# A change to a kernel

A Trainium2 kernel in raw Bass. Each change is traced through the code before it is run; then its result is given, and at the end why.

## The inputs

From the reference program:

~~~python
D_MODEL = 2048
BATCH = 1
SEQ = 256
DEPTH = 1
HEAD_DIM = 128
MIX_WIDTH = D_MODEL
A_WIDTH = MIX_WIDTH // 2
B_WIDTH = MIX_WIDTH - A_WIDTH
A_HEADS = A_WIDTH // HEAD_DIM
B_SUB_DIM = HEAD_DIM // 2
B_HEADS = B_WIDTH // (2 * B_SUB_DIM)
B_VDIM = 2 * B_SUB_DIM
IN_WIDTH = 3 * A_WIDTH + 3 * B_WIDTH
D_FF = 5632
ROPE_THETA = 500000.0
ROPE_FRACTION = 4
DILATED_PATTERNS = ((128, 1), (512, 4), (2048, 16))
Q_BLOCK = 128
EPS = 1e-6
kernel_name = "hybrid_dilated_diff_macaron_block"
_drawn_inputs = setup_inputs
def setup_inputs(seed: int = 0) -> dict:
    key = jax.random.key(seed)
    ks = jax.random.split(key, 20)
    f32 = jnp.float32
    def nrm(k, shape, scale):
        return jax.random.normal(k, shape, f32) * scale
    def gain(k, shape):
        return 1.0 + 0.02 * jax.random.normal(k, shape, f32)
    return {
        "x": jax.random.normal(ks[0], (BATCH, SEQ, D_MODEL), f32),
        "ffn1_norm": gain(ks[1], (DEPTH, D_MODEL)),
        "ffn1_w_in": nrm(ks[2], (DEPTH, D_MODEL, 2 * D_FF), D_MODEL ** -0.5),
        "ffn1_w_out": nrm(ks[3], (DEPTH, D_FF, D_MODEL), D_FF ** -0.5),
        "mix_norm": gain(ks[4], (DEPTH, D_MODEL)),
        "w_in": nrm(ks[5], (DEPTH, D_MODEL, IN_WIDTH), D_MODEL ** -0.5),
        "a_q_norm": gain(ks[6], (DEPTH, HEAD_DIM)),
        "a_k_norm": gain(ks[7], (DEPTH, HEAD_DIM)),
        "b_q_norm": gain(ks[8], (DEPTH, B_SUB_DIM)),
        "b_k_norm": gain(ks[9], (DEPTH, B_SUB_DIM)),
        "lambda_q1": nrm(ks[10], (DEPTH, B_SUB_DIM), 0.1),
        "lambda_k1": nrm(ks[11], (DEPTH, B_SUB_DIM), 0.1),
        "lambda_q2": nrm(ks[12], (DEPTH, B_SUB_DIM), 0.1),
        "lambda_k2": nrm(ks[13], (DEPTH, B_SUB_DIM), 0.1),
        "a_out_norm": gain(ks[14], (DEPTH, HEAD_DIM)),
        "b_out_norm": gain(ks[15], (DEPTH, B_VDIM)),
        "w_out": nrm(ks[16], (DEPTH, MIX_WIDTH, D_MODEL), MIX_WIDTH ** -0.5),
        "ffn2_norm": gain(ks[17], (DEPTH, D_MODEL)),
        "ffn2_w_in": nrm(ks[18], (DEPTH, D_MODEL, 2 * D_FF), D_MODEL ** -0.5),
        "ffn2_w_out": nrm(ks[19], (DEPTH, D_FF, D_MODEL), D_FF ** -0.5),
    }
def setup_inputs(seed=0):
    import zlib
    import numpy as np
    out = dict(_drawn_inputs(seed))
    spreads = {}
    factors = {'ffn1_norm': 4.724,
     'a_q_norm': 5.378,
     'a_k_norm': 5.477,
     'b_q_norm': 6.316,
     'b_k_norm': 5.483,
     'lambda_q1': 200.0,
     'a_out_norm': 99.676,
     'b_out_norm': 123.568,
     'ffn2_norm': 26.12,
     'lambda_q2': 59.568,
     'lambda_k2': 26.12}
    for name, (base, spread) in spreads.items():
        noise = np.random.default_rng([zlib.crc32(name.encode()), seed]).standard_normal(out[name].shape)
        drawn = base * np.exp(spread * noise) if base else spread * noise
        out[name] = __import__('jax').numpy.asarray(drawn.astype(out[name].dtype))
    for name, factor in factors.items():
        out[name] = (out[name] * factor).astype(out[name].dtype)
    return out
~~~

## The kernel

This version passes the check below. Parts that the changes do not touch are left out, as marked.

~~~python
from contextlib import ExitStack
import numpy as np
import concourse.bass as bass
from concourse import mybir
ALU = mybir.AluOpType
ACT = mybir.ActivationFunctionType
F32 = mybir.dt.float32
F32R = mybir.dt.float32r
I32 = mybir.dt.int32
AX_X = mybir.AxisListType.X
P = 128
SEQ = 256
TT = SEQ // P
D = 2048
FF = 5632
HD = 128
SUB = 64
NC = 512
KT = 4
KD = D // P
KF = FF // P
EPS = 1e-6
ROPE_THETA = 500000.0
PATTERNS = ((128, 1), (512, 4), (2048, 16))
SCALE_A = HD ** -0.5
SCALE_B = SUB ** -0.5
LAMBDA_INIT = 0.8 - 0.6 * float(np.exp(-0.3 * 0))
MASKED = -1e30
ROOT_MAGIC = 0x5F3759DF
RAW = 4
RING = 4
UK = 2
PARTS_D = [KT] * (KD // KT)
PARTS_F = [KT] * 8 + [3] * 4
assert sum(PARTS_F) == KF and len(PARTS_F) % RAW == 0
UNITS_D, UNITS_F = 2 * len(PARTS_D), 2 * len(PARTS_F)
FFN_ITERS = FF // NC
HEADS_C = NC // HD
GROUP_AT = (2, 3, 0, 1)
GROUPS = len(GROUP_AT)
IN_UNITS = 20
IN_LOOPS = FFN_ITERS - 1
IN_FIRST = 16
IN_PIECES = ((0, 0), (0, 1), (0, 2), (0, 3), (1, 3), (1, 0), (1, 1), (1, 2))
IN_FREED = (2, 4, 6, 11, 14, 16, 18, 20)
IN_RAW = ((0, 0, 2), (0, 2, 2), (1, 0, 2), (1, 2, 2), (2, 0, 2), (2, 2, 2),
# ... lines 47 to 49 left out
SUM_OF = {P5: 1, P7: 2, P6: 3, P4: 4}
assert len(IN_RAW) == IN_UNITS and IN_UNITS % RING == 0
B_GROUPS = 2
HEADS = GROUPS * HEADS_C
B_HEADS = B_GROUPS * HEADS_C
SEG = 3 * len(PARTS_D)
N_IN, N_OUT, N_QKV, N_PROJ = FFN_ITERS * 8, 4 * len(PARTS_F), GROUPS * SEG, 4 * len(PARTS_D)
PROJ_ORDER = [(c, j) for j in range(3) for c in (0, 1)] + [(2, 0), (2, 1), (2, 2), (0, 3), (1, 3), (2, 3)] + [(3, j) for j in range(4)]
PROJ_BANK = (0, 1, 2, 1)
PIECE = np.cumsum([0, N_IN, N_OUT, N_QKV, N_PROJ, N_IN, N_OUT]).tolist()
UNITS_IN = IN_FIRST + IN_LOOPS * IN_UNITS
UNIT = np.cumsum([0, UNITS_IN, 2 * N_OUT, 2 * N_QKV, 2 * N_PROJ, UNITS_IN, 2 * N_OUT]).tolist()
READS = np.cumsum([[0, 0, 0], [FFN_ITERS, 0, 0], [2, 2, 0], [6, 6, 0], [1, 2, 1], [FFN_ITERS, 0, 0], [2, 2, 0]], axis=0).tolist()
IN1, OUT1, QKV, PROJ, IN2, OUT2 = range(6)
ROWS = np.cumsum([0, 4, FFN_ITERS, 4, 4, 4, FFN_ITERS]).tolist()
R_NORM1, R_FFN1, R_NORMX, R_MIX, R_NORM2, R_FFN2 = range(6)
TAIL = (0, 1, 1, 1, 1, 1, 2, 1, 1, 1, 1, 1, 1, 1, 2)
assert len(TAIL) == SEG + 3 and sum(TAIL) <= 2 * PROJ_ORDER.index((0, 3))
assert sum(TAIL[:SEG - 1]) <= 2 * PROJ_ORDER.index((2, 0))
XG_TURN = {21: 0, 24: 1, 27: 2}
XG_UPDATE = {23: 0, 25: 1, 27: 2, 35: 3}
XG_SQUARE = {24: 0, 26: 1, 29: 2}
def shape_constants():
    q, k = np.arange(SEQ)[:, None], np.arange(SEQ)[None, :]
    held = sum(((k - q) % d == 0) & (abs(k - q) <= w // 2) for w, d in PATTERNS)
    mask = np.where(held > 0, np.log(np.maximum(held, 1)) / SCALE_A, MASKED).astype(np.float32)
    parts = [np.eye(P, dtype=np.float32), mask.reshape(TT, P, SEQ).transpose(1, 0, 2).reshape(P, -1)]
    for width in (HD, SUB):
        rd = width // 4
        inv = (np.float32(ROPE_THETA) ** (-np.arange(0, rd, 2, dtype=np.float32) / np.float32(rd))).astype(np.float32)
        ang = np.arange(SEQ, dtype=np.float32)[:, None] * inv[None, :]
        for f in (np.cos, np.sin):
            parts.append(f(ang).astype(np.float32).reshape(TT, P, rd // 2).transpose(1, 0, 2).reshape(P, -1))
    return np.ascontiguousarray(np.concatenate(parts, axis=1))
N_ROPE = 2 * TT * 16 + 2 * TT * 8
N_CONST = P + TT * SEQ + N_ROPE
def hybrid_layer_kernel(nc, x, ffn1_norm, ffn1_w_in, ffn1_w_out, mix_norm, w_in, a_q_norm, a_k_norm, b_q_norm,
                        b_k_norm, lambda_q1, lambda_k1, lambda_q2, lambda_k2, a_out_norm, b_out_norm, w_out,
                        ffn2_norm, ffn2_w_in, ffn2_w_out, consts, out):
    x_dram = x[0].rearrange("(t p) d -> p t d", p=P)
    out_dram = out[0].rearrange("(t p) d -> p t d", p=P)
    def tiled(w):
        return w[0].rearrange("(c p) n -> p c n", p=P)
    with ExitStack() as ctx:
        def sb(name, shape, dt=F32, stack=ctx):
            return stack.enter_context(nc.sbuf_tensor(name, shape, dt))
        def sem(name):
            return ctx.enter_context(nc.semaphore(name))
        cst = sb("cst", [P, P + N_ROPE])
        x_sb = sb("x_sb", [P, TT, D])
        rows = sb("rows", [P, 2, TT, NC])
        with ExitStack() as gained:
            gain_row = sb("gain_row", [P, D], F32, gained)
        s_hi = sb("s_hi", [P, 4, UK, P], F32R)
        s_lo = sb("s_lo", [P, 4, UK, P], F32R)
        h_hi = sb("h_hi", [P, KD, SEQ], F32R)
        h_lo = sb("h_lo", [P, KD, SEQ], F32R)
        w_raw = sb("w_raw", [P, RAW, KT, NC])
        w_hi = sb("w_hi", [P, RING, UK, NC], F32R)
        w_lo = sb("w_lo", [P, RING, UK, NC], F32R)
        gains = sb("gains", [P, 4 * HD + 2 * SUB])
        dump = sb("dump", [P, NC], mybir.dt.bfloat16)
        sumsq = sb("sumsq", [P, TT, 4])
        rstd = sb("rstd", [P, TT])
        lam = sb("lam", [P, 4])
        root = sb("root", [P, 104])
        with ExitStack() as hidden:
            act_hi = sb("act_hi", [P, KF, SEQ], F32R, hidden)
            act_lo = sb("act_lo", [P, KF, SEQ], F32R, hidden)
        with ExitStack() as attention:
            mix_hi = sb("mix_hi", [P, KD, SEQ], F32R, attention)
            mix_lo = sb("mix_lo", [P, KD, SEQ], F32R, attention)
            qkv = sb("qkv", [P, 2, 3, TT, NC], F32, attention)
            squares = sb("squares", [P, TT, NC], F32, attention)
            rot = sb("rot", [P, 4, P], F32, attention)
            masked = sb("masked", [P, TT, SEQ], F32, attention)
            mask = sb("mask", [P, TT, SEQ], F32, attention)
            probs = sb("probs", [P, 2, TT, SEQ], F32, attention)
            weights = sb("weights", [P, TT, SEQ], F32, attention)
            qk_t = sb("qk_t", [P, 2, SEQ], F32, attention)
            w_t = sb("w_t", [P, TT, SEQ], F32, attention)
            head_sq = sb("head_sq", [P, TT, HD], F32, attention)
            head_ss = sb("head_ss", [P, TT * HEADS_C], F32, attention)
            head_rstd = sb("head_rstd", [P, TT * HEADS_C], F32, attention)
            lam_in = sb("lam_in", [P, 4, SUB], F32, attention)
            lam_prod = sb("lam_prod", [P, 2, SUB], F32, attention)
            qk_ss = sb("qk_ss", [P, TT * 8], F32, attention)
            qk_rstd = sb("qk_rstd", [P, TT * 8], F32, attention)
            row_max = sb("row_max", [P, 4], F32, attention)
            neg_max = sb("neg_max", [P, 4], F32, attention)
            row_sum = sb("row_sum", [P, 4], F32, attention)
            row_inv = sb("row_inv", [P, 2, 4], F32, attention)
            neg_lam_inv = sb("neg_lam_inv", [P, 2], F32, attention)
        acc = [ctx.enter_context(nc.psum_tensor(f"acc{i}", [P, TT, NC], F32)) for i in range(2)]
        turn = [ctx.enter_context(nc.psum_tensor(f"turn{i}", [P, TT * NC], F32)) for i in range(2)]
        turn4 = [t[:, :].rearrange("p (k s) -> p k s", s=SEQ) for t in turn]
        qk_turn = turn[0][:, 0:NC].rearrange("p (a s) -> p a s", s=SEQ)
        head_acc = turn[0][:, 0:TT * HD].rearrange("p (t d) -> p t d", d=HD)
        w_turn = turn[0][:, NC:2 * NC].rearrange("p (a s) -> p a s", s=SEQ)
        score = turn[1][:, :].rearrange("p (c t s) -> p c t s", t=TT, s=SEQ)
        partial = [turn[1][:, i * NC:(i + 1) * NC] for i in range(2)]
        banks = acc + [turn[1][:, :].rearrange("p (t n) -> p t n", n=NC)]
        ident = cst[:, 0:P]
        at = P
        rope = []
        for half in (16, 8):
            table = cst[:, at:at + 2 * TT * half].rearrange("p (f t r) -> p f t r", f=2, t=TT)
            rope.append((table[:, 0], table[:, 1]))
            at += 2 * TT * half
        g_aq, g_ak, g_ao, g_bo = (gains[:, HD * i:HD * (i + 1)] for i in range(4))
        g_bq, g_bk = (gains[:, 4 * HD + SUB * i:4 * HD + SUB * (i + 1)] for i in range(2))
        x_landed = [sem(f"x_landed{c}") for c in range(4)]
        ident_landed = sem("ident_landed")
        const_landed = sem("const_landed")
        mask_landed = sem("mask_landed")
        gain_landed = sem("gain_landed")
        raw_landed = [sem(f"raw_landed{i}") for i in range(RAW)]
        hi_ready = sem("hi_ready")
        lo_ready = sem("lo_ready")
        units_used = sem("units_used")
        bank_free = [sem(f"bank_free{i}") for i in range(3)]
        rows_ready = sem("rows_ready")
        rows_turned = sem("rows_turned")
        turn_hi = sem("turn_hi")
        turn_split = sem("turn_split")
        x_squared = sem("x_squared")
        dve_chain = sem("dve_chain")
        pool_chain = sem("pool_chain")
        rstd_ready = sem("rstd_ready")
        half_copied = sem("half_copied")
        s_raw_ready = sem("s_raw_ready")
        s_hi_ready = sem("s_hi_ready")
        s_ready = sem("s_ready")
        sum_ready = sem("sum_ready")
        partial_copied = sem("partial_copied")
        partial_added = sem("partial_added")
        up_ready = sem("up_ready")
        gated = sem("gated")
        lam_sums = sem("lam_sums")
        lam_exps = sem("lam_exps")
        qk_squared = sem("qk_squared")
        qk_summed = sem("qk_summed")
        qk_scaled = sem("qk_scaled")
        qk_normed = sem("qk_normed")
        qk_turned = sem("qk_turned")
        qk_t_ready = sem("qk_t_ready")
        scored = sem("scored")
        max_ready = sem("max_ready")
        probs_ready = sem("probs_ready")
        weights_ready = sem("weights_ready")
        w_turned = sem("w_turned")
        w_t_ready = sem("w_t_ready")
        head_done = sem("head_done")
        head_moved = sem("head_moved")
        head_copied = sem("head_copied")
        stored = sem("stored")
        def place(stage, q):
            if stage == PROJ:
                return PROJ_BANK[q], PROJ_BANK[:q].count(PROJ_BANK[q])
            return q % 2, q // 2
        def wait_read(eng, stage, q):
            b, before = place(stage, q)
            eng.wait_ge(bank_free[b], READS[stage][b] + before + 1)
        def turned_at(s):
            u, phase = divmod(s, 3)
            return phase == 2 and (u == HEADS or u % HEADS_C == 1 and u > 1)
        def unit_k(parts, v):
            k0, count = sum(parts[:v // 2]), parts[v // 2]
            return (k0 + UK, count - UK) if v % 2 else (k0, UK)
        def tail():
            return [(SEG * (GROUPS - 1) + i, sum(TAIL[:i]), count) for i, count in enumerate(TAIL)]
        xg_at = [1, 0, 1, 0]
        block = ctx.enter_context(nc.Block())
        @block.sync
        def _(sp):
            def load(src, col, k0, count, slot, freed=None):
                if freed is not None:
                    sp.wait_ge(lo_ready, freed)
                sp.dma_start(w_raw[:, slot % RAW, 0:count, :],
                             src[:, k0:k0 + count, bass.ds(col, NC)]).then_inc(raw_landed[slot % RAW], 16)
            def load_chunk(src, col, parts, stage, p0, first=0):
                for j in range(first, len(parts)):
                    load(src, col, sum(parts[:j]), parts[j], j, 2 * (p0 + j - RAW + 1) + UNIT[stage])
            def load_first(src, s_in, first=0):
                for n in range(first, 2 * len(PARTS_D)):
                    load(src, n // len(PARTS_D) * FF, n % len(PARTS_D) * KT, KT, n, UNIT[s_in] + 2 * (n - RAW + 1))
            def load_in(src, s_in, i):
                base = UNIT[s_in] + IN_FIRST
                for n, (half, piece) in enumerate(IN_PIECES):
                    if n >= RAW:
                        freed = i * IN_UNITS + (base + IN_FREED[n - RAW])
                    else:
                        freed = i * IN_UNITS + (base - IN_UNITS + IN_FREED[n + RAW])
                    load(src, i * NC + (NC + half * FF), piece * KT, KT, n, freed)
            def ffn(w1, w2, s_in, s_out, gain):
                gate_up = tiled(w1)
                if s_in == IN2:
                    load_first(gate_up, s_in)
                with sp.Fori(0, IN_LOOPS) as i:
                    load_in(gate_up, s_in, i)
                down = tiled(w2)
                for j in range(RAW):
                    load(down, 0, sum(PARTS_F[:j]), PARTS_F[j], j, UNIT[s_out] - IN_UNITS + IN_FREED[j + RAW])
                if gain is not None:
                    sp.wait_ge(units_used, UNIT[s_out] - IN_UNITS + P7 + 1)
                    sp.dma_start(gain_row[:, :], gain.to_broadcast([P, D])).then_inc(gain_landed, 16)
                load_chunk(down, 0, PARTS_F, s_out, 0, RAW)
                with sp.Fori(1, 4) as n:
                    load_chunk(down, n * NC, PARTS_F, s_out, n * len(PARTS_F))
            gate_up1 = tiled(ffn1_w_in)
            for c in range(4):
                cols = slice(c * NC, (c + 1) * NC)
                sp.dma_start(x_sb[:, :, cols], x_dram[:, :, cols]).then_inc(x_landed[c], 16)
                sp.dma_start(gain_row[:, cols], ffn1_norm[:, cols].to_broadcast([P, NC])).then_inc(x_landed[c], 16)
                if c:
                    load(gate_up1, 0, KT * (c - 1), KT, c - 1)
            load(gate_up1, 0, KT * 3, KT, 3)
            sp.dma_start(cst[:, P:P + N_ROPE], consts[:, P + TT * SEQ:N_CONST]).then_inc(const_landed, 16)
            for gain, dst in ((a_q_norm, g_aq), (a_k_norm, g_ak), (a_out_norm, g_ao), (b_out_norm, g_bo),
                              (b_q_norm, g_bq), (b_k_norm, g_bk)):
                sp.dma_start(dst, gain.to_broadcast([P, gain.shape[1]])).then_inc(const_landed, 16)
            for n, vec in enumerate((lambda_q1, lambda_k1, lambda_q2, lambda_k2)):
                sp.dma_start(lam_in[:, n, :], vec.to_broadcast([P, SUB])).then_inc(const_landed, 16)
            load_first(gate_up1, IN1, RAW)
            ffn(ffn1_w_in, ffn1_w_out, IN1, OUT1, mix_norm)
            qkv_w = tiled(w_in)
            for g in range(GROUPS):
                base = (GROUP_AT[g] // 2) * 3 * (D // 2) + (GROUP_AT[g] % 2) * NC
                for kind in range(3):
                    load_chunk(qkv_w, base + kind * (D // 2), PARTS_D, QKV, SEG * g + 4 * kind)
                if g == 0:
                    sp.wait_ge(units_used, UNIT[QKV])
                    sp.dma_start(mask[:, :, :], consts[:, P:P + TT * SEQ]
                                 .rearrange("p (t s) -> p t s", t=TT)).then_inc(mask_landed, 16)
            sp.wait_ge(rows_ready, ROWS[R_MIX])
            sp.dma_start(gain_row[:, :], ffn2_norm.to_broadcast([P, D])).then_inc(gain_landed, 16)
            proj_w = tiled(w_out)
            for n, (c, j) in enumerate(PROJ_ORDER):
                load(proj_w, c * NC, GROUP_AT[j] * KT, KT, n, 2 * (n - RAW + 1) + UNIT[PROJ])
            ffn(ffn2_w_in, ffn2_w_out, IN2, OUT2, None)
            for c in range(4):
                wait_read(sp, OUT2, c)
                sp.dma_start(out_dram[:, :, c * NC:(c + 1) * NC],
                             x_sb[:, :, c * NC:(c + 1) * NC]).then_inc(stored, 16)
            sp.wait_ge(stored, 64)
        @block.tensor
        def _(pe):
            def unit(u, slot, k0, count, lhs, bank, first, last):
                pe.wait_ge(lo_ready, u + 1)
                for kk in range(count):
                    for t in range(TT):
                        hi, lo = (a[:, k0 + kk, t * P:(t + 1) * P] for a in lhs)
                        o = banks[bank][:, t, :]
                        nc.tensor.matmul(o, hi, w_hi[:, slot, kk, :], start=first and kk == 0, stop=False)
                        nc.tensor.matmul(o, hi, w_lo[:, slot, kk, :], start=False, stop=False)
                        mm = nc.tensor.matmul(o, lo, w_hi[:, slot, kk, :], start=False,
                                              stop=last and kk == count - 1)
                mm.then_inc(units_used, 1)
            def chunk(parts, u0, vs, lhs, bank, split=None):
                for v in vs:
                    if split is not None and v % 2 == 0:
                        pe.wait_ge(turn_split, split + v // 2 + 1)
                    k0, count = unit_k(parts, v)
                    unit(u0 + v, v % RING, k0, count, lhs, bank, v == 0, v == 2 * len(parts) - 1)
            def bank_wait(stage, b, uses):
                if not isinstance(uses, int) or READS[stage][b] + uses:
                    pe.wait_ge(bank_free[b], uses + READS[stage][b])
            def turn_rows(r, buf, split, pair=None):
                pair = buf if pair is None else pair
                pe.wait_ge(rows_ready, r + 1)
                if split is not None:
                    pe.wait_ge(turn_split, split)
                for k in range(4):
                    for t in range(TT):
                        mm = nc.tensor.transpose(turn4[pair][:, k, t * P:(t + 1) * P],
                                                 rows[:, buf, t, k * P:(k + 1) * P], ident)
                mm.then_inc(rows_turned, 1)
            h, act = (h_hi, h_lo), (act_hi, act_lo)
            def in_unit(u0, v, k0, count, bank, start, stop):
                unit(u0 + v, v % RING, k0, count, h, bank, start, stop)
            def form(u0, v, lhs, o, start, stop):
                pe.wait_ge(lo_ready, u0 + v + 1)
                hi, lo = lhs
                for kk in range(UK):
                    nc.tensor.matmul(o, hi[:, kk, :], w_hi[:, v % RING, kk, :], start=start and kk == 0, stop=False)
                    nc.tensor.matmul(o, hi[:, kk, :], w_lo[:, v % RING, kk, :], start=False, stop=False)
                    mm = nc.tensor.matmul(o, lo[:, kk, :], w_hi[:, v % RING, kk, :], start=False,
                                          stop=stop and kk == UK - 1)
                mm.then_inc(units_used, 1)
            def block_of(k0, t):
                return tuple(a[:, k0:k0 + UK, t * P:(t + 1) * P] for a in h)
            def sum_of(n):
                return s_hi[:, n - 1], s_lo[:, n - 1]
# ... lines 343 to 355 left out
            def hidden(s_in, i, r0, n):
# ... lines 357 to 376 left out
                for v in range(P7 + 1, IN_UNITS):
# ... lines 378 to 380 left out
                    for kk in range(count):
                        for t in range(TT):
# ... lines 383 to 387 left out
                            mm = nc.tensor.matmul(o, lo, w_hi[:, v % RING, kk, :], start=False,
                                                  stop=v == IN_UNITS - 1 and kk == count - 1)
                    mm.then_inc(units_used, 1)
            def down(s_out, i, r0, turns):
                for b in range(2):
                    u0 = i * (2 * UNITS_F) + UNIT[s_out] + b * UNITS_F
                    bank_wait(s_out, b, i)
                    chunk(PARTS_F, u0, range(4), act, b)
                    if b < turns:
                        r = i * 2 + (r0 + FFN_ITERS - 1 + b)
                        turn_rows(r, b, r - b)
                    chunk(PARTS_F, u0, range(4, 20), act, b)
                    pe.wait_ge(turn_split, r0 + FFN_ITERS)
                    chunk(PARTS_F, u0, range(20, UNITS_F), act, b)
            def ffn(s_in, s_out, r0, n, final):
                hidden_first(s_in, r0)
                with pe.Fori(0, IN_LOOPS) as i:
                    hidden(s_in, i, r0, n)
                if final:
                    down(s_out, 0, r0, 1)
                    down(s_out, 1, r0, 0)
                else:
                    with pe.Fori(0, 2) as i:
                        down(s_out, i, r0, 2)
            def turn_qk(u):
                g, n = divmod(u, HEADS_C)
                pe.wait_ge(qk_normed, 2 * g + 2)
                if u >= 2:
                    pe.wait_ge(head_copied, u - 1)
                for a in range(2):
                    for t in range(TT):
                        mm = nc.tensor.transpose(qk_turn[:, a, t * P:(t + 1) * P],
                                                 qkv[:, g % 2, a, t, n * HD:(n + 1) * HD], ident)
                mm.then_inc(qk_turned, 1)
            def scores(u):
                pe.wait_ge(qk_t_ready, u + 1)
                if u:
                    pe.wait_ge(probs_ready, u)
                subs = 2 if u < B_HEADS else 1
                width = HD // subs
                for c in range(subs):
                    part = slice(c * width, (c + 1) * width)
                    for t in range(TT):
                        mm = nc.tensor.matmul(score[:, c, t, :], qk_t[part, 0, t * P:(t + 1) * P],
                                              qk_t[part, 1, :], start=True, stop=True)
                mm.then_inc(scored, 1)
            def turn_weights(u):
                pe.wait_ge(weights_ready, u + 1)
                src = weights if u < B_HEADS else probs[:, 0]
                for kt in range(TT):
                    for t in range(TT):
                        mm = nc.tensor.transpose(w_turn[:, kt, t * P:(t + 1) * P],
                                                 src[:, t, kt * P:(kt + 1) * P], ident)
                mm.then_inc(w_turned, 1)
            def values(u):
                g, n = divmod(u, HEADS_C)
                pe.wait_ge(w_t_ready, u + 1)
                wait_read(pe, QKV, 3 * g + 2)
                if u + 1 < HEADS:
                    pe.wait_ge(qk_t_ready, u + 2)
                for t in range(TT):
                    for kt in range(TT):
# ... lines 450 to 492 left out
            for g in range(GROUPS):
                for j in range(SEG):
                    q = 3 * g + j // 4
                    if j % 4 == 0:
                        bank_wait(QKV, q % 2, q // 2)
                    chunk(PARTS_D, UNIT[QKV] + 8 * q, range(2 * (j % 4), 2 * (j % 4) + 2), h, q % 2,
                          ROWS[R_NORMX] if q == 0 else None)
# ... lines 500 to 514 left out
        def _(act):
            def split_hi(stage, first, last, parts):
                for v in range(first, last):
                    u = UNIT[stage] + v
                    count = unit_k(parts, v % (2 * len(parts)))[1]
                    act.wait_ge(raw_landed[v // 2 % RAW], (PIECE[stage] // RAW + v // 2 // RAW + 1) * 16)
                    if u >= RING:
                        act.wait_ge(units_used, u - RING + 1)
                    k0 = v % 2 * UK
                    nc.scalar.activation(w_hi[:, v % RING, 0:count, :], w_raw[:, v // 2 % RAW, k0:k0 + count, :],
                                         ACT.Copy).then_inc(hi_ready, 1)
            def split_in_hi(s_in, i, n, first, last):
                for v in range(first, last):
                    later, w = divmod(v, IN_UNITS)
                    piece, k0, count = IN_RAW[w]
                    if w in SUM_OF:
                        act.wait_ge(sum_ready, i * 4 + (4 * IN_LOOPS * n + SUM_OF[w]))
                    else:
                        act.wait_ge(raw_landed[piece % RAW],
                                    i * 32 + (PIECE[s_in] // RAW + 2 * later + piece // RAW + 3) * 16)
                    act.wait_ge(units_used, i * IN_UNITS + (UNIT[s_in] + IN_FIRST + v - RING + 1))
                    nc.scalar.activation(w_hi[:, v % RING, 0:count, :], w_raw[:, piece % RAW, k0:k0 + count, :],
                                         ACT.Copy).then_inc(hi_ready, 1)
            def turn_split_hi(r, dst, k, pair):
                act.wait_ge(rows_turned, r + 1)
                nc.scalar.activation(dst[:, bass.ds(k, 4), :], turn4[pair], ACT.Copy).then_inc(turn_hi, 1)
            def square_x(n, c):
                for t in range(TT):
                    before = 2 * (4 * n + c) + t
                    if before:
                        act.wait_ge(x_squared, before)
                    nc.scalar.activation(dump[:, :], x_sb[:, t, c * NC:(c + 1) * NC],
                                         ACT.Square, accum_out=sumsq[:, t, c:c + 1]).then_inc(x_squared, 1)
            def copy_partial(s_in, i):
                act.wait_ge(units_used, i * IN_UNITS + (UNIT[s_in] + IN_FIRST + P1 + 1))
                nc.scalar.activation(rows[:, 0, 0, :], partial[0], ACT.Copy).then_inc(partial_copied, 1)
            def silu(s_in, i):
                act.wait_ge(bank_free[0], i + (READS[s_in][0] + 2))
                for t in range(TT):
                    s = nc.scalar.activation(rows[:, 0, t, :], rows[:, 0, t, :], ACT.Silu, scale=rstd[:, t:t + 1])
                s.then_inc(gated, 1)
            def hidden(s_in, i, n):
                split_in_hi(s_in, i, n, 8, 10)
                copy_partial(s_in, i)
                split_in_hi(s_in, i, n, 10, 18)
                silu(s_in, i)
                split_in_hi(s_in, i, n, 18, 24)
            def ffn(s_in, s_out, r0, n, updated, final):
# ... lines 563 to 569 left out
                nc.scalar.activation(rows[:, 1, 0, :].rearrange("p (k s) -> p k s", s=SEQ), turn4[0][:, 0:UK, :],
                                     ACT.Copy).then_inc(half_copied, 1)
                split_hi(s_in, 9, 10, PARTS_D)
                act.wait_ge(s_raw_ready, n + 1)
                nc.scalar.activation(s_hi[:, :, :, :].rearrange("p f k s -> p (f k s)"),
                                     rows[:, 0, :, :].rearrange("p t n -> p (t n)"), ACT.Copy).then_inc(s_hi_ready, 1)
                split_hi(s_in, 10, 12, PARTS_D)
                act.wait_ge(s_ready, n + 1)
                act.wait_ge(rstd_ready, 2 * n + 1)
                act.wait_ge(units_used, UNIT[s_in] + UNITS_D)
                for t in range(TT):
                    s = nc.scalar.activation(rows[:, 0, t, :], acc[0][:, t, :], ACT.Silu, scale=rstd[:, t:t + 1])
# ... lines 582 to 587 left out
                for c in range(4):
# ... lines 589 to 597 left out
                    elif not final:
                        turn_split_hi(r, h_hi, 4 * (c - 1), xg_at[c - 1])
                    last = first + UNITS_F if final and c == 3 else first + UNITS_F + 4
                    split_hi(s_out, first + 8, last, PARTS_F)
            def copy_chunk(q):
                g, kind = divmod(q, 3)
                act.wait_ge(units_used, UNIT[QKV] + UNITS_D * (q + 1))
                if g >= 2:
                    if kind < 2:
                        act.wait_ge(qk_turned, HEADS_C * (g - 1))
                    else:
                        act.wait_ge(head_done, HEADS_C * (g - 1))
                for t in range(TT):
                    s = nc.scalar.activation(qkv[:, g % 2, kind, t, :], acc[q % 2][:, t, :], ACT.Copy,
                                             scale=rstd[:, t:t + 1])
                s.then_inc(bank_free[q % 2], 1)
                if kind < 2:
                    m = 2 * g + kind
                    if m:
                        act.wait_ge(qk_summed, m)
                    wait_read(act, QKV, q)
                    nc.scalar.activation(squares[:, :, :], qkv[:, g % 2, kind, :, :], ACT.Square).then_inc(qk_squared, 1)
            def copy_qk_t(u):
                act.wait_ge(qk_turned, u + 1)
                if u:
                    act.wait_ge(scored, u)
                nc.scalar.activation(qk_t[:, :, :], qk_turn, ACT.Copy).then_inc(qk_t_ready, 1)
            def exps(u):
                act.wait_ge(max_ready, u + 1)
                if u:
                    act.wait_ge(w_turned, u)
                    act.wait_ge(weights_ready, u)
                subs = 2 if u < B_HEADS else 1
                for c in range(subs):
                    for t in range(TT):
                        i = TT * c + t
                        src = masked[:, t, :] if subs == 1 else score[:, c, t, :]
                        s = nc.scalar.activation(probs[:, c, t, :], src, ACT.Exp, bias=neg_max[:, i:i + 1],
                                                 scale=SCALE_A if subs == 1 else SCALE_B,
                                                 accum_out=row_sum[:, i:i + 1])
                s.then_inc(probs_ready, 1)
            def copy_w_t(u):
                act.wait_ge(w_turned, u + 1)
                if u:
                    act.wait_ge(head_done, u)
                nc.scalar.activation(w_t[:, :, :], w_turn, ACT.Copy).then_inc(w_t_ready, 1)
            def copy_head(u):
                g, n = divmod(u, HEADS_C)
# ... lines 646 to 651 left out
                for t in range(TT):
                    scale = 1.0 if u < B_HEADS else row_inv[:, u % 2, t:t + 1]
                    s = nc.scalar.activation(rows[:, g % 2, t, n * HD:(n + 1) * HD], head_acc[:, t, :], ACT.Copy,
                                             scale=scale)
                s.then_inc(head_moved, 1)
                act.wait_ge(head_moved, u + 1)
# ... lines 658 to 723 left out
        def _(dve):
            chain = [0]
            def link(ins):
                chain[0] += 1
                ins.then_inc(dve_chain, 1)
                dve.wait_ge(dve_chain, chain[0])
            def split_lo(stage, first, last, parts):
                for v in range(first, last):
                    count = unit_k(parts, v % (2 * len(parts)))[1]
                    dve.wait_ge(hi_ready, UNIT[stage] + v + 1)
                    k0 = v % 2 * UK
                    nc.vector.tensor_tensor(w_lo[:, v % RING, 0:count, :], w_raw[:, v // 2 % RAW, k0:k0 + count, :],
                                            w_hi[:, v % RING, 0:count, :].bitcast(F32),
                                            ALU.subtract).then_inc(lo_ready, 1)
            def split_in_lo(s_in, i, first, last):
                for v in range(first, last):
                    piece, k0, count = IN_RAW[v % IN_UNITS]
                    dve.wait_ge(hi_ready, i * IN_UNITS + (UNIT[s_in] + IN_FIRST + v + 1))
                    nc.vector.tensor_tensor(w_lo[:, v % RING, 0:count, :], w_raw[:, piece % RAW, k0:k0 + count, :],
                                            w_hi[:, v % RING, 0:count, :].bitcast(F32),
                                            ALU.subtract).then_inc(lo_ready, 1)
            def weight_sum(o, a, b, op):
                nc.vector.tensor_tensor(o, a, b, op).then_inc(sum_ready, 1)
            def turn_split_lo(r, dst_hi, dst_lo, k, pair):
                dve.wait_ge(turn_hi, r + 1)
                nc.vector.tensor_tensor(dst_lo[:, bass.ds(k, 4), :], turn4[pair],
                                        dst_hi[:, bass.ds(k, 4), :].bitcast(F32),
                                        ALU.subtract).then_inc(turn_split, 1)
            def inverse_root(y, src, width, done=None, count=0):
                n = y.shape[1]
                mean, square, bits = root[:, 0:n], root[:, 16:16 + n], root[:, 32:32 + n].bitcast(I32)
# ... lines 755 to 766 left out
            def norm_factor(n):
                dve.wait_ge(x_squared, 8 * (n + 1))
                link(nc.vector.tensor_reduce(rstd[:, :], sumsq[:, :, :], AX_X, ALU.add))
                inverse_root(rstd[:, :], rstd[:, :], D, rstd_ready, n + 1)
            def gain_x(r, c, turned):
                if turned:
                    dve.wait_ge(rows_turned, turned)
                cols = slice(c * NC, (c + 1) * NC)
                nc.vector.tensor_tensor(rows[:, xg_at[c], :, :], x_sb[:, :, cols],
                                        gain_row[:, cols].unsqueeze(1).to_broadcast([P, TT, NC]),
                                        ALU.mult).then_inc(rows_ready, 1)
            def add(o, psum, other):
                return nc.vector.tensor_tensor(o, psum, other, ALU.add)
            def hidden(s_in, i, n, r):
# ... lines 781 to 796 left out
                split_in_lo(s_in, i, 9, 13)
                dve.wait_ge(units_used, i * IN_UNITS + (u0 + P6 + 1))
                dve.wait_ge(partial_copied, copies + 1)
                add(rows[:, 1, 0, :], partial[0], rows[:, 0, 0, :]).then_inc(partial_copied, 1)
                split_in_lo(s_in, i, 13, 16)
                dve.wait_ge(units_used, i * IN_UNITS + (u0 + P7 + 1))
                dve.wait_ge(partial_copied, copies + 2)
                add(rows[:, 0, 1, :], partial[0], rows[:, 1, 0, :]).then_inc(partial_copied, 1)
# ... lines 805 to 810 left out
                split_in_lo(s_in, i, 17, 24)
                dve.wait_ge(units_used, i * IN_UNITS + (u0 + IN_UNITS))
                add(rows[:, 1, :, :], acc[1][:, :, :], rows[:, 1, :, :]).then_inc(up_ready, 1)
                dve.wait_ge(up_ready, done)
# ... lines 815 to 819 left out
            def activation_sums(n):
                x_1 = rows[:, 1, 0, :].rearrange("p (k s) -> p k s", s=SEQ)
                a_11, a_21 = x_1[:, :, 0:P], x_1[:, :, P:2 * P]
                a_12, a_22 = turn4[0][:, UK:2 * UK, 0:P], turn4[0][:, UK:2 * UK, P:2 * P]
                sums = rows[:, 0, :, :].rearrange("p t (g k s) -> p (t g) k s", g=2, k=UK)
                dve.wait_ge(half_copied, n + 1)
                link(nc.vector.tensor_tensor(sums[:, 0], a_22, a_21, ALU.add))
                nc.vector.tensor_tensor(sums[:, 2], a_11, a_21, ALU.subtract)
                link(nc.vector.tensor_tensor(sums[:, 1], sums[:, 0], a_11, ALU.subtract))
                nc.vector.tensor_tensor(sums[:, 3], a_12, sums[:, 1], ALU.subtract).then_inc(s_raw_ready, 1)
            def split_sums(n):
                dve.wait_ge(s_hi_ready, n + 1)
                nc.vector.tensor_tensor(s_lo[:, :, :, :].rearrange("p f k s -> p (f k s)"),
                                        rows[:, 0, :, :].rearrange("p t n -> p (t n)"),
                                        s_hi[:, :, :, :].rearrange("p f k s -> p (f k s)").bitcast(F32),
                                        ALU.subtract).then_inc(s_ready, 1)
            def update_x(stage, c, units, weight):
                dve.wait_ge(units_used, UNIT[stage] + units)
                bank = place(stage, c)[0]
                for t in range(TT):
                    o = x_sb[:, t, c * NC:(c + 1) * NC]
                    s = nc.vector.scalar_tensor_tensor(o, banks[bank][:, t, :], weight, o, ALU.mult, ALU.add)
                s.then_inc(bank_free[bank], 1)
                wait_read(dve, stage, c)
            def ffn(s_in, s_out, r0, n, final):
# ... lines 845 to 854 left out
                dve.wait_ge(bank_free[0], READS[s_in][0] + 1)
                dve.wait_ge(units_used, UNIT[s_in] + 2 * UNITS_D)
                for t in range(TT):
                    s = nc.vector.scalar_tensor_tensor(rows[:, 0, t, :], acc[1][:, t, :], rstd[:, t:t + 1],
                                                       rows[:, 0, t, :], ALU.mult, ALU.mult)
                s.then_inc(rows_ready, 1)
                with dve.Fori(0, IN_LOOPS) as i:
                    hidden(s_in, i, n, i + r0)
                for c in range(4):
                    first = c * UNITS_F
                    split_lo(s_out, first + 4, first + 8, PARTS_F)
                    r = r0 + FFN_ITERS - 1 + c
                    if c == 0:
                        turn_split_lo(r, act_hi, act_lo, KF - 4, 0)
                    elif not final:
                        turn_split_lo(r, h_hi, h_lo, 4 * (c - 1), xg_at[c - 1])
                    last = first + UNITS_F if final and c == 3 else first + UNITS_F + 4
                    split_lo(s_out, first + 8, last, PARTS_F)
                    update_x(s_out, c, UNITS_F * (c + 1), 0.5)
                    if not final:
                        if c == 0:
                            dve.wait_ge(gain_landed, 16)
                        gain_x(r + 1, c, r)
            def lambda_sums():
                dve.wait_ge(const_landed, 16 * 11)
                pairs = lam_in[:, :, :].rearrange("p (n two) d -> p n two d", two=2)
                link(nc.vector.tensor_tensor(lam_prod[:, :, :], pairs[:, :, 0, :], pairs[:, :, 1, :], ALU.mult))
                nc.vector.tensor_reduce(lam[:, 0:2], lam_prod[:, :, :], AX_X, ALU.add).then_inc(lam_sums, 1)
                link(nc.vector.tensor_scalar(g_bo, g_bo, 1.0 - LAMBDA_INIT, None, ALU.mult))
            def negative_lambda():
                dve.wait_ge(lam_exps, 1)
                link(nc.vector.tensor_tensor(lam[:, 0:1], lam[:, 3:4], lam[:, 2:3], ALU.subtract))
                link(nc.vector.tensor_scalar(lam[:, 1:2], lam[:, 0:1], -LAMBDA_INIT, None, ALU.add))
            def scale_qk(m):
                g, kind = divmod(m, 2)
                width = SUB if g < B_GROUPS else HD
                heads = NC // width
                ss, inv = qk_ss[:, 0:TT * heads], qk_rstd[:, 0:TT * heads]
                dve.wait_ge(qk_squared, m + 1)
                nc.vector.tensor_reduce(ss.rearrange("p (t h) -> p t h", t=TT),
                                        squares[:, :, :].rearrange("p t (h d) -> p t h d", d=width),
                                        AX_X, ALU.add).then_inc(qk_summed, 1)
                dve.wait_ge(qk_summed, m + 1)
                inverse_root(inv, ss, width)
                for t in range(TT):
                    o = qkv[:, g % 2, kind, t, :].rearrange("p (h d) -> p h d", d=width)
                    s = nc.vector.tensor_tensor(o, o, inv[:, t * heads:(t + 1) * heads].unsqueeze(2)
                                                .to_broadcast([P, heads, width]), ALU.mult)
                s.then_inc(qk_scaled, 1)
            def maxima(u):
                dve.wait_ge(scored, u + 1)
                if u:
                    dve.wait_ge(probs_ready, u)
                if u >= B_HEADS:
                    dve.wait_ge(mask_landed, 16)
                    link(nc.vector.tensor_tensor(masked[:, :, :], score[:, 0], mask[:, :, :], ALU.add))
                    link(nc.vector.tensor_reduce(row_max[:, 0:TT], masked[:, :, :], AX_X, ALU.max))
                    nc.vector.tensor_scalar(neg_max[:, 0:TT], row_max[:, 0:TT], -SCALE_A, None,
                                            ALU.mult).then_inc(max_ready, 1)
                else:
                    link(nc.vector.tensor_reduce(row_max[:, :], score.rearrange("p c t s -> p (c t) s"), AX_X, ALU.max))
                    nc.vector.tensor_scalar(neg_max[:, :], row_max[:, :], -SCALE_B, None,
                                            ALU.mult).then_inc(max_ready, 1)
            def finish_weights(u):
                dve.wait_ge(probs_ready, u + 1)
# ... lines 920 to 936 left out
            def norm_heads(g, first=0, last=HEADS_C):
                dve.wait_ge(head_copied, HEADS_C * g + last)
                inverse_root(head_rstd[:, TT * first:TT * last], head_ss[:, TT * first:TT * last], HD)
                for n in range(first, last):
                    for t in range(TT):
                        o = rows[:, g % 2, t, n * HD:(n + 1) * HD]
                        i = TT * n + t
                        s = nc.vector.scalar_tensor_tensor(o, o, head_rstd[:, i:i + 1], g_bo if g < B_GROUPS else g_ao,
                                                           ALU.mult, ALU.mult)
                if last == HEADS_C:
                    s.then_inc(rows_ready, 1)
            def attention_step(s):
                u, phase = divmod(s, 3)
                if phase == 1 and u < HEADS:
                    maxima(u)
            def attention_late(s):
                u, phase = divmod(s, 3)
                if phase == 1:
                    if u < HEADS:
                        finish_weights(u)
                    if u == HEADS - 1:
                        norm_heads(GROUPS - 1, 0, HEADS_C - 1)
                    if u == HEADS:
                        norm_heads(GROUPS - 1, HEADS_C - 1)
                if phase == 2 and 0 < u < HEADS and u % HEADS_C == 0:
                    norm_heads(u // HEADS_C - 1)
            def turn_mixed(s):
                g = s // 3 // HEADS_C - 1
                turn_split_lo(ROWS[R_MIX] + g, mix_hi, mix_lo, 4 * g, 0)
# ... lines 966 to 1004 left out
            turn_mixed(SEG * GROUPS + 2)
            for v in range(sum(TAIL) + 4, 2 * len(PROJ_ORDER) + 4):
                split_lo(PROJ, v, v + 1, PARTS_D)
                if v in XG_UPDATE:
                    c = XG_UPDATE[v]
                    update_x(PROJ, c, v - 3, 1.0)
                    if c == 0:
                        dve.wait_ge(gain_landed, 32)
                    r = ROWS[R_NORM2] + c
                    gain_x(r, c, r if c == 0 else r - 1)
                if v - 4 in XG_TURN:
                    c = XG_TURN[v - 4]
                    turn_split_lo(ROWS[R_NORM2] + c, h_hi, h_lo, 4 * c, 0)
            ffn(IN2, OUT2, ROWS[R_FFN2], 1, True)
        @block.gpsimd
        def _(pool):
            chain = [0]
            def link(ins):
                chain[0] += 1
                ins.then_inc(pool_chain, 1)
                pool.wait_ge(pool_chain, chain[0])
            pool.wait_ge(const_landed, 16 * 11)
            for m in range(2 * GROUPS):
                g, kind = divmod(m, 2)
                width = SUB if g < B_GROUPS else HD
                heads, half = NC // width, width // 8
                gain = (g_bq, g_bk)[kind] if g < B_GROUPS else (g_aq, g_ak)[kind]
                cos, sin = rope[g < B_GROUPS]
                whole = qkv[:, g % 2, kind, :, :].rearrange("p t (h d) -> p (t h) d", d=width)
                pool.wait_ge(qk_scaled, m + 1)
                link(nc.gpsimd.tensor_tensor(whole, whole, gain.unsqueeze(1).to_broadcast([P, TT * heads, width]),
                                             ALU.mult))
                rows4 = qkv[:, g % 2, kind, :, :].rearrange("p t (h d) -> p t h d", d=width)
                x1, x2 = rows4[:, :, :, 0:half], rows4[:, :, :, half:2 * half]
                temps = [rot[:, n, :].rearrange("p (t h r) -> p t h r", t=TT, h=heads) for n in range(4)]
                for n, (v, f) in enumerate(((x1, cos), (x2, sin), (x2, cos), (x1, sin))):
                    s = nc.gpsimd.tensor_tensor(temps[n], v, f.unsqueeze(2).to_broadcast([P, TT, heads, half]), ALU.mult)
                link(s)
                nc.gpsimd.tensor_tensor(x1, temps[0], temps[1], ALU.subtract)
                nc.gpsimd.tensor_tensor(x2, temps[2], temps[3], ALU.add).then_inc(qk_normed, 1)
_INS = ["x", "ffn1_norm", "ffn1_w_in", "ffn1_w_out", "mix_norm", "w_in", "a_q_norm", "a_k_norm", "b_q_norm",
        "b_k_norm", "lambda_q1", "lambda_k1", "lambda_q2", "lambda_k2", "a_out_norm", "b_out_norm", "w_out",
        "ffn2_norm", "ffn2_w_in", "ffn2_w_out"]
def kernel(**inputs):
    import concourse.bacc as bacc
    from concourse.bass_utils import run_bass_kernel_spmd
    nc = bacc.Bacc("TRN2", target_bir_lowering=False, num_devices=1, dynamic_dma_scratch_size=1024)
    arrays = {f"in_{name}": np.ascontiguousarray(inputs[name]) for name in _INS}
    arrays["in_consts"] = shape_constants()
    args = [nc.dram_tensor(n, a.shape, mybir.dt.from_np(a.dtype), kind="ExternalInput").ap()
            for n, a in arrays.items()]
    out = nc.dram_tensor("out_y", (1, SEQ, D), F32, kind="ExternalOutput").ap()
    hybrid_layer_kernel(nc, *args, out)
    r = run_bass_kernel_spmd(nc, [arrays], core_ids=[0])
    return r.results[0]["out_y"]
~~~

## The check

Each version is built for the chip and then run in the instruction-level simulator with its race detector on. The run must end, and the outputs must be finite and agree with the reference within bounds. A version can fail by a data race, a semaphore race, a deadlock, NaN or inf, wrong values, a read of memory that it has not written, or a refusal by the build. The simulator fills memory that was never written with NaN and refuses most reads of bytes that still belong to an earlier tile.

## Change 1, to the kernel above

~~~diff
--- before.py
+++ after.py
@@ -112,7 +112,8 @@
         sumsq = sb("sumsq", [P, TT, 4])
         rstd = sb("rstd", [P, TT])
         lam = sb("lam", [P, 4])
-        root = sb("root", [P, 104])
+        root = sb("root", [P, 100])
+        gain_col = sb("gain_col", [P, 4])
         with ExitStack() as hidden:
             act_hi = sb("act_hi", [P, KF, SEQ], F32R, hidden)
             act_lo = sb("act_lo", [P, KF, SEQ], F32R, hidden)
@@ -132,6 +133,8 @@
             head_ss = sb("head_ss", [P, TT * HEADS_C], F32, attention)
             head_rstd = sb("head_rstd", [P, TT * HEADS_C], F32, attention)
             lam_in = sb("lam_in", [P, 4, SUB], F32, attention)
+            turns_a = sb("turns_a", [P, 2, 4, TT, HD // 8], F32, attention)
+            turns_b = sb("turns_b", [P, 2, 4, TT, SUB // 8], F32, attention)
             lam_prod = sb("lam_prod", [P, 2, SUB], F32, attention)
             qk_ss = sb("qk_ss", [P, TT * 8], F32, attention)
             qk_rstd = sb("qk_rstd", [P, TT * 8], F32, attention)
@@ -191,6 +194,7 @@
         qk_summed = sem("qk_summed")
         qk_scaled = sem("qk_scaled")
         qk_normed = sem("qk_normed")
+        col_ready = sem("col_ready")
         qk_turned = sem("qk_turned")
         qk_t_ready = sem("qk_t_ready")
         scored = sem("scored")
@@ -268,6 +272,12 @@
             for gain, dst in ((a_q_norm, g_aq), (a_k_norm, g_ak), (a_out_norm, g_ao), (b_out_norm, g_bo),
                               (b_q_norm, g_bq), (b_k_norm, g_bk)):
                 sp.dma_start(dst, gain.to_broadcast([P, gain.shape[1]])).then_inc(const_landed, 16)
+            for n, gain in enumerate((a_q_norm, a_k_norm)):
+                sp.dma_start(gain_col[:, n:n + 1], gain.rearrange("o d -> d o")).then_inc(const_landed, 16)
+            for n, gain in enumerate((b_q_norm, b_k_norm)):
+                for c in range(2):
+                    sp.dma_start(gain_col[SUB * c:SUB * (c + 1), TT + n:TT + n + 1],
+                                 gain.rearrange("o d -> d o")).then_inc(const_landed, 16)
             for n, vec in enumerate((lambda_q1, lambda_k1, lambda_q2, lambda_k2)):
                 sp.dma_start(lam_in[:, n, :], vec.to_broadcast([P, SUB])).then_inc(const_landed, 16)
             load_first(gate_up1, IN1, RAW)
@@ -621,7 +631,12 @@
                 act.wait_ge(qk_turned, u + 1)
                 if u:
                     act.wait_ge(scored, u)
-                nc.scalar.activation(qk_t[:, :, :], qk_turn, ACT.Copy).then_inc(qk_t_ready, 1)
+                if u == 0:
+                    act.wait_ge(col_ready, 3)
+                for a in range(2):
+                    n = a + (TT if u < B_HEADS else 0)
+                    s = nc.scalar.activation(qk_t[:, a, :], qk_turn[:, a, :], ACT.Copy, scale=gain_col[:, n:n + 1])
+                s.then_inc(qk_t_ready, 1)
             def exps(u):
                 act.wait_ge(max_ready, u + 1)
                 if u:
@@ -876,7 +891,7 @@
                             dve.wait_ge(gain_landed, 16)
                         gain_x(r + 1, c, r)
             def lambda_sums():
-                dve.wait_ge(const_landed, 16 * 11)
+                dve.wait_ge(const_landed, 16 * 17)
                 pairs = lam_in[:, :, :].rearrange("p (n two) d -> p n two d", two=2)
                 link(nc.vector.tensor_tensor(lam_prod[:, :, :], pairs[:, :, 0, :], pairs[:, :, 1, :], ALU.mult))
                 nc.vector.tensor_reduce(lam[:, 0:2], lam_prod[:, :, :], AX_X, ALU.add).then_inc(lam_sums, 1)
@@ -1023,22 +1038,30 @@
                 chain[0] += 1
                 ins.then_inc(pool_chain, 1)
                 pool.wait_ge(pool_chain, chain[0])
-            pool.wait_ge(const_landed, 16 * 11)
+            pool.wait_ge(const_landed, 16 * 17)
+            nc.gpsimd.memset(gain_col[0:HD // 4, 0:2], 1.0).then_inc(col_ready, 1)
+            for c in range(2):
+                nc.gpsimd.memset(gain_col[SUB * c:SUB * c + SUB // 4, 2:4], 1.0).then_inc(col_ready, 1)
+            pool.wait_ge(units_used, UNIT[QKV])
+            for turns, (cos, sin), norms in ((turns_a, rope[0], (g_aq, g_ak)), (turns_b, rope[1], (g_bq, g_bk))):
+                half = turns.shape[4]
+                for kind, gain in enumerate(norms):
+                    g_1, g_2 = (gain[:, half * n:half * (n + 1)].unsqueeze(1).to_broadcast([P, TT, half]) for n in range(2))
+                    for n, (f, g) in enumerate(((cos, g_1), (sin, g_2), (cos, g_2), (sin, g_1))):
+                        s = nc.gpsimd.tensor_tensor(turns[:, kind, n, :, :], f, g, ALU.mult)
+            link(s)
             for m in range(2 * GROUPS):
                 g, kind = divmod(m, 2)
                 width = SUB if g < B_GROUPS else HD
                 heads, half = NC // width, width // 8
-                gain = (g_bq, g_bk)[kind] if g < B_GROUPS else (g_aq, g_ak)[kind]
-                cos, sin = rope[g < B_GROUPS]
-                whole = qkv[:, g % 2, kind, :, :].rearrange("p t (h d) -> p (t h) d", d=width)
+                turns = turns_b if g < B_GROUPS else turns_a
                 pool.wait_ge(qk_scaled, m + 1)
-                link(nc.gpsimd.tensor_tensor(whole, whole, gain.unsqueeze(1).to_broadcast([P, TT * heads, width]),
-                                             ALU.mult))
                 rows4 = qkv[:, g % 2, kind, :, :].rearrange("p t (h d) -> p t h d", d=width)
                 x1, x2 = rows4[:, :, :, 0:half], rows4[:, :, :, half:2 * half]
                 temps = [rot[:, n, :].rearrange("p (t h r) -> p t h r", t=TT, h=heads) for n in range(4)]
-                for n, (v, f) in enumerate(((x1, cos), (x2, sin), (x2, cos), (x1, sin))):
-                    s = nc.gpsimd.tensor_tensor(temps[n], v, f.unsqueeze(2).to_broadcast([P, TT, heads, half]), ALU.mult)
+                for n, v in enumerate((x1, x2, x2, x1)):
+                    f = turns[:, kind, n, :, :].unsqueeze(2).to_broadcast([P, TT, heads, half])
+                    s = nc.gpsimd.tensor_tensor(temps[n], v, f, ALU.mult)
                 link(s)
                 nc.gpsimd.tensor_tensor(x1, temps[0], temps[1], ALU.subtract)
                 nc.gpsimd.tensor_tensor(x2, temps[2], temps[3], ALU.add).then_inc(qk_normed, 1)
~~~

### Trace

1. The diff, hunk by hunk.
- `root` shrinks from `[P, 104]` to `[P, 100]`; new `gain_col [P, 4]` in the outer stack.
- New `turns_a [P, 2, 4, TT, 16]` and `turns_b [P, 2, 4, TT, 8]` in the `attention` stack, after `lam_in`.
- New semaphore `col_ready`.
- Sync queue: six more DMAs on `const_landed`, writing gains down the partitions of `gain_col`.
- `copy_qk_t`: two scaled copies, `scale=gain_col[:, n:n + 1]`, a wait on `col_ready` at `u == 0`.
- `lambda_sums`: `const_landed` wait becomes `16 * 17`.
- GpSimd: wait `16 * 17`, three memsets into `gain_col`, wait on `units_used`, tables `turns_*` built, whole-tile gain multiply and its `link` removed, rope products read `turns`.

2. Does `root` still hold its views? The printed views are `root[:, 0:n]`, `root[:, 16:16 + n]`, `root[:, 32:32 + n]`, with n at most `TT * 8` = 16, so they end at column 48. The rest of `inverse_root` is left out and is not guessed at. The 4 columns removed equal the 4 columns of `gain_col`.

3. Space. The `hidden` stack holds 2 × 44 × 256 × 4 = 90112 bytes per partition. The `attention` stack before, in bytes: mix 32768, qkv 24576, squares 4096, rot 2048, masked 2048, mask 2048, probs 4096, weights 2048, qk_t 2048, w_t 2048, head_sq 1024, head_ss and head_rstd 64. That is 78912, the offset of `lam_in`. `lam_in` takes 1024, to 79936. `turns_a` takes 2×4×2×16×4 = 1024, to 80960; `turns_b` takes 512, to 81472. `lam_prod` 512 and the small tiles (216 bytes) end near 82200. This is below 90112, so the peak stays with `hidden`.

4. Aliasing with the hidden tiles. `hidden` closes before `attention` opens, so both start at one base. `act_lo` begins at 45056 with 1024 bytes per k row. `turns_a` covers `act_lo` rows 34.06 to 35.06, `turns_b` up to row 35.6. Are the tables written while FFN1 still uses `act_lo`? The line `pool.wait_ge(units_used, UNIT[QKV])` holds GpSimd until every OUT1 unit has completed on TensorE, and those units are the last readers of `act`. The VectorE writes of `act_lo` precede them through `turn_split`. The `mask` DMA uses the same wait for the same reason. FFN2 rewrites `act_lo` after PROJ, which follows the heads, which wait on `qk_normed` from the last GpSimd reads. Closed both ways.

5. `lam_prod` and the small tiles shift by 1536 bytes but stay inside the `act_lo` span, as before. `lam_in` keeps its offset. The call site of `lambda_sums` is left out; the tile was an alias of `act_lo` before and still is, written by VectorE, which also writes `act_lo`.

6. Count on `const_landed`. Before: 1 rope table, 6 gains, 4 lambda vectors = 11. Added: 2 + 2×2 = 6. Total 17, value 272. Both printed waiters wait for `16 * 17`, the full total, so only the completion of all 17 DMAs meets it. A wait left at 176 in an unprinted line cannot be seen.

7. The new DMAs. `a_q_norm` is `[1, 128]`; `"o d -> d o"` gives `[128, 1]` into `gain_col[:, 0:1]`, and `a_k_norm` into column 1. `b_q_norm` gives `[64, 1]` into partitions 0:64 and 64:128 of column `TT + 0` = 2, `b_k_norm` into column 3. Same dtype, no cast, plain copy on the Sync queue; partitions come from dim 0 on the SBUF side. Each descriptor moves one element, 128 at most, far under the 65,535 limit that the Trainium skill's page "DMA: Bandwidth & Descriptors" gives. All 128 × 4 elements are written once.

8. The memsets. `gain_col[0:32, 0:2]`, `gain_col[0:16, 2:4]`, `gain_col[64:80, 2:4]` are set to 1.0. They overwrite DMA data, ordered by the wait for 272. The three regions are disjoint, so no order among them is needed. Start partitions are 0 and 64, SBUF operands, legal for GpSimd. Each increments `col_ready` by 1; the single wait is for 3, the total.

9. ScalarE reads `gain_col`. `act.wait_ge(col_ready, 3)` stands at u = 0, and later u follow in the same instruction stream. The DMA-written partitions are ordered through the chain DMA → `const_landed` 272 → memsets → `col_ready`. No cycle: the memsets depend only on DMAs issued before `load_first`, behind loads with `freed=None`.

10. The split copy. `qk_turn[:, a, :]` is 256 fp32 in the first bank of `turn[0]`; both copies are on ScalarE and write disjoint halves of `qk_t`. `qk_t_ready` rises on the second only. The Trainium skill's page "PSUM — Partial Sum Buffer" states that the ScalarE queue is strict FIFO and that an attached increment fires on completion; `exps` and `copy_chunk` signal the same way. The count stays one per head: u = 0 gives 1, u = 7 gives 8, u = 15 gives 16. `values` waits `qk_t_ready` u + 2 before writing `head_acc` in that bank, still after both reads.

11. Column choice. `u < B_HEADS` (0 to 7): n = 2, 3; after the transpose, partition p is the head dimension, sub-heads at 0:64 and 64:128, matching column layout. u = 8 to 15: n = 0, 1. `turn_qk` puts q at a = 0 and k at a = 1, matching the order q, k.

12. The arithmetic. Old: x1' = g1·x1·cos − g2·x2·sin, x2' = g2·x2·cos + g1·x1·sin. New tables: n0 = cos·g1, n1 = sin·g2, n2 = cos·g2, n3 = sin·g1, paired with `(x1, x2, x2, x1)`. temps0 − temps1 and temps2 + temps3 give the same sums. `half` is 16 for A, 8 for B, equal to `width // 8`. Rotated dims are 0:32 for A and 0:16 per B sub-head, exactly where `gain_col` is 1.0. Other dims get the gain once, in the copy. `rope[0]` is the 16-wide table, paired with `turns_a`. `temps` shapes 2×4×16 and 2×8×8 fill 128. Only fp32 rounding order differs.

13. GpSimd neighbours. The 16 table writes are disjoint and end in `link(s)`, so the first read follows a wait. The removed `link` also stood between iteration m's subtract/add, which read `rot`, and iteration m+1's writes of `rot`. Is that write-after-read now open? What remains is `pool.wait_ge(qk_scaled, m + 1)`, which comes from VectorE. The Trainium skill's page "GPSIMD Engine Reference" warns that consecutive instructions are no barrier between cores; here every operand spans all 128 partitions, each core reads and rewrites only its own 16, in its own order. In the old code the multiply's link gave order only by that same queue order. The read of `qkv` is covered by `qk_scaled`, and `link(s)` still guards the reads of `temps`.

14. Weighing. Counts, shapes, space and arithmetic agree. The riskiest new access is the write of `turns_*` over `act_lo`, closed by `pool.wait_ge(units_used, UNIT[QKV])`. Residual doubts, possible and not certain: the same-engine reuse of `rot` without a wait, and the unprinted use of `root`. The forecast is a pass.

Verdict before the run: it passes the check (chance of passing: 62 in 100).

### Result

The version failed with a data race.

~~~text
RaceCondition: Serialization hazard (Pool instruction with Q7 core 0 writing SBUF partitions 64-79 then Pool instruction with Q7 core 4 writing SBUF partitions 64-79): the earlier instruction is Pool instruction #7 and engine Pool is only synchronized with Pool instructions through #4 when the current instruction issues; two Q7 cores both reading, or both writing, the same 16 SBUF partitions at the same time can corrupt data and hang the Pool engine (seen on trn2 hardware). Make the Pool engine wait for the earlier instruction's completion before it issues the current one.
Earlier instruction:
I-9502 :  PL Memset out=[dt.float32@gain_col_set+258:[[4, 16], [1, 2]]] mode=Const constant=1065353216  update:S[col_ready]++1
Current instruction:
I-9504 :  PL TensorTensor wait:S[units_used]>=312 out=[dt.float32@turns_a_set:[[256, 128], [1, 32]]] in=[dt.float32@cst_set+128:[[224, 128], [1, 32]], dt.float32@gains_set:[[640, 128], [0, 2], [1, 16]]] op=AluOpType.mult 
~~~

## Trying a fix

The message names Pool instruction #7, `I-9502`, the third memset: it writes `gain_col` at partitions 64-79 and increments `col_ready`. Q7 cores are counted from the operand's start partition, so with start 64 core 0 does it. `I-9504` is the first table product, writing `turns_a` from partition 0 over 128 partitions, where core 4 serves 64-79. It waits only for `units_used`, raised by TensorE, so Pool is synchronized only through #4 and both cores may write those partitions together. The change's memset at `SUB * c` with c = 1 set this off. The repair must wait for that memset before any full-height Pool instruction. `col_ready` reaches 3 only when all three memsets are done; one wait before the tables supplies it. No other printed Pool compute operand starts off partition 0.

~~~diff
--- before.py
+++ after.py
@@ -1043,4 +1043,5 @@
             for c in range(2):
                 nc.gpsimd.memset(gain_col[SUB * c:SUB * c + SUB // 4, 2:4], 1.0).then_inc(col_ready, 1)
+            pool.wait_ge(col_ready, 3)
             pool.wait_ge(units_used, UNIT[QKV])
             for turns, (cos, sin), norms in ((turns_a, rope[0], (g_aq, g_ak)), (turns_b, rope[1], (g_bq, g_bk))):
~~~

Three memsets add one each to `col_ready`, so the new wait for 3 holds Pool until all are complete, before the `turns_a` and `turns_b` writes. Among the memsets, partitions 0-15 and 64-79 fall to core 0, and 16-31 to core 1, so they do not cross. No increment follows and no cycle arises; space is unchanged. The remaining doubt is `rot`, rewritten after the previous iteration's reads without the removed `link`; each core orders its own lanes, which favours a pass. Chance of passing: 77 in 100.

The patched version failed with a data race.

~~~text
RaceCondition: Single-core race (core 0)
WRITE(rot) without proper synchronization with prior op READ(rot) which is Pool instruction #29, but this WRITE is only synchronized with Pool instructions through #28.
Prior Instruction I-9528 :  PL TensorTensor wait:S[pool_chain]>=2 out=[dt.float32@qkv_set:[[6144, 128], [64, 16], [1, 8]]] in=[dt.float32@rot_set:[[512, 128], [1, 128]], dt.float32@rot_set+128:[[512, 128], [1, 128]]] op=AluOpType.subtract 
Current Instruction I-9531 :  PL TensorTensor wait:S[qk_scaled]>=2 out=[dt.float32@rot_set:[[512, 128], [1, 128]]] in=[dt.float32@qkv_set+1024:[[6144, 128], [64, 16], [1, 8]], dt.float32@turns_b_set+64:[[128, 128], [8, 2], [0, 8], [1, 8]]] op=AluOpType.mult 
~~~

### A second try, on top of the first

The first fault is gone; another that it hid now shows. Prior `I-9528`, Pool #29, is the subtract of m = 0 reading `rot` columns 0 to 63. Current `I-9531` is the first product of m = 1, writing columns 0 to 31; its wait is `qk_scaled` at 2. That count comes from VectorE, which does not wait for these Pool reads, so Pool is synchronized only through #28, the last product, which `link(s)` covered. The old `link` on the whole-tile multiply completed after the subtract and add, and so ordered them; the change deleted it. The repair needs completion of the preceding add before `rot` is rewritten. That add raises `qk_normed` to m, and waiting for m covers #29 and the add in every iteration, without restoring the multiply.

~~~diff
--- before.py
+++ after.py
@@ -1057,4 +1057,6 @@
                 heads, half = NC // width, width // 8
                 turns = turns_b if g < B_GROUPS else turns_a
+                if m:
+                    pool.wait_ge(qk_normed, m)
                 pool.wait_ge(qk_scaled, m + 1)
                 rows4 = qkv[:, g % 2, kind, :, :].rearrange("p t (h d) -> p t h d", d=width)
~~~

Before iteration m exactly m adds have been issued, so `qk_normed` must reach m from work already queued; the wait cannot block itself. The next increment is issued after it, so the count is unambiguous, and the TensorE waits keep their totals. All four parts of `rot` are then free for reuse. No memory is added. The left-out uses of `root` and other unprinted accesses remain a small risk; the printed arithmetic and the other waits favour a pass. Chance of passing: 88 in 100.

The patched version passed the check.

The run bears out both waits together; the `rot` wait was not run alone, and the patched version was not run on a chip. The patch supplies both completions that the messages ask for and keeps the change. The `col_ready` wait closes the hazard of two cores on partitions 64-79. The `rot` wait meets the check's rule; each core reads and rewrites only its own 16 partitions of `rot`, in its own order, so nothing printed shows that a chip would have gone wrong without it. The second try's column ranges are false: each `rot[:, n, :]` holds 128 columns, so the subtract reads columns 0 to 255 and the product writes columns 0 to 127.

## Why change 1 failed

For the memset the deciding rule comes from the message: two Q7 cores may not both read, or both write, the same 16 partitions without a wait on a Pool completion between them, even where the bytes differ. Before the change every printed GpSimd compute operand started at partition 0, so each core kept its own 16 partitions. The message says that such overlap can corrupt data and hang the Pool engine, as seen on trn2.

For `rot`, the second message asks for the completion of an earlier read before the same engine writes over it; queue order does not count. The deleted `link` on the whole-tile multiply had supplied that completion.

The trace in hindsight. Step 8 stopped short. Its sentence "The three regions are disjoint, so no order among them is needed." holds, since the patched version adds no wait among the memsets; but the step compared bytes, and among the memsets only. No step looked at the pair of the last memset and the first `turns_a` product. Step 13 covered the tables and `rot`, where "every operand spans all 128 partitions", and never applied the warning about cores to the memsets, the first printed GpSimd instructions on part of the partitions. The code showed `col_ready` waited on by ScalarE alone, never by `pool`.

Step 13 also claimed that the old link "gave order only by that same queue order". That is false: `link` waits on `pool_chain` for the completion of the multiply, issued after the previous subtract and add, before `rot` is rewritten. Step 14 kept the reuse as a residual doubt, and with the memset ordered the check refused exactly that reuse. The counts 17 and 272 and the byte sums hold.

To carry over. When a change adds a GpSimd compute instruction, count the cores from the start partition of each operand and compare it with the GpSimd compute instructions before and after it. Where a different core would read, or write, the same 16 partitions in both instructions, even in another tensor, GpSimd must wait for the completion of the earlier one before it issues the later one. A wait on another engine's semaphore does not count unless that engine raises it after a wait, its own or one in a chain through other engines, that covers the same completion. When a change deletes an instruction with its wait, list every buffer reuse that the wait also ordered.
